# A change to a kernel

A Trainium2 kernel in raw Bass. Each change is traced through the code before it is run; then its result is given, and at the end why.

## The inputs

From the reference program:

~~~python
D_MODEL = 1024
BATCH = 1
SEQ = 128
DEPTH = 2
DEC_BATCH = 1
DEC_SEQ = 128
PAST_LEN = 128
GRID_W = 64
MIX_WIDTH = D_MODEL
DA_HEADS = 4
DA_QK = 64
DA_V = 2 * DA_QK
DA_WIDTH = DA_HEADS * DA_V
NA_HEADS = 4
NA_DIM = 64
NA_WIDTH = NA_HEADS * NA_DIM
NA_ROWS = 8
NA_COLS = 16
NA_QBLOCK = 16
NA_KBAND = 2 * NA_COLS
POOL_WINDOWS = (2, 4, 8, 16)
POOL_CH = 64
POOL_WIDTH = len(POOL_WINDOWS) * POOL_CH
IN_COLS = 3 * DA_WIDTH + 3 * NA_WIDTH + POOL_WIDTH
ROPE_THETA = 10000.0
Q_BLOCK = 128
N_EXPERTS = 64
TOP_K = 8
N_GROUPS = 8
TOPK_GROUPS = 4
EXPERT_DIM = 256
SHARED_DIM = 256
ROUTED_SCALE = 2.5
EPS = 1e-6
NEG = -1e30
kernel_name = 'hybrid_diffattn_natten_pool_moe_prefix_step'
_drawn_inputs = setup_inputs
def setup_inputs(seed: int = 0) -> dict:
    key = jax.random.key(seed)
    ks = iter(jax.random.split(key, 40))
    D = D_MODEL
    def nrm(shape, s):
        return jax.random.normal(next(ks), shape, jnp.float32) * s
    return {
        'x_prompt': nrm((BATCH, SEQ, D), 1.0),
        'x_sample': nrm((DEC_BATCH, DEC_SEQ, D), 1.0),
        'cache_diff_k': nrm((DEC_BATCH, DEPTH, PAST_LEN, DA_HEADS, 2 * DA_QK), 1.0),
        'cache_diff_v': nrm((DEC_BATCH, DEPTH, PAST_LEN, DA_HEADS, DA_V), 1.0),
        'cache_na_k': nrm((DEC_BATCH, DEPTH, PAST_LEN, NA_HEADS, NA_DIM), 1.0),
        'cache_na_v': nrm((DEC_BATCH, DEPTH, PAST_LEN, NA_HEADS, NA_DIM), 1.0),
        'c': nrm((DEC_BATCH, D), 1.0),
        'c_ctx': nrm((D,), 1.0),
        'w_ada': nrm((DEPTH, D, 6 * D), 0.5 * D ** -0.5),
        'b_ada': nrm((DEPTH, 6 * D), 0.02),
        'g_pre_mix': 1.0 + nrm((DEPTH, D), 0.02),
        'g_post_mix': 1.0 + nrm((DEPTH, D), 0.02),
        'g_pre_ffn': 1.0 + nrm((DEPTH, D), 0.02),
        'g_post_ffn': 1.0 + nrm((DEPTH, D), 0.02),
        'w_in': nrm((DEPTH, D, IN_COLS), D ** -0.5),
        'w_out': nrm((DEPTH, MIX_WIDTH, D), MIX_WIDTH ** -0.5),
        'diff_lambda': nrm((DEPTH, 4, DA_QK), 0.1),
        'g_diff': 1.0 + nrm((DEPTH, DA_V), 0.02),
        'na_bias': nrm((DEPTH, NA_HEADS, 2 * NA_ROWS - 1, 2 * NA_COLS - 1), 0.1),
        'pool_w': nrm((DEPTH, len(POOL_WINDOWS), POOL_CH, POOL_CH), POOL_CH ** -0.5),
        'pool_scale': 1.0 + nrm((DEPTH, POOL_WIDTH), 0.02),
        'w_router': nrm((DEPTH, D, N_EXPERTS), D ** -0.5),
        'b_router': nrm((DEPTH, N_EXPERTS), 0.01),
        'w_gate': nrm((DEPTH, N_EXPERTS, D, EXPERT_DIM), D ** -0.5),
        'w_up': nrm((DEPTH, N_EXPERTS, D, EXPERT_DIM), D ** -0.5),
        'w_down': nrm((DEPTH, N_EXPERTS, EXPERT_DIM, D), EXPERT_DIM ** -0.5),
        'ws_gate': nrm((DEPTH, D, SHARED_DIM), D ** -0.5),
        'ws_up': nrm((DEPTH, D, SHARED_DIM), D ** -0.5),
        'ws_down': nrm((DEPTH, SHARED_DIM, D), SHARED_DIM ** -0.5),
    }
def setup_inputs(seed=0):
    import zlib
    import numpy as np
    out = dict(_drawn_inputs(seed))
    spreads = {}
    factors = {'g_post_ffn': 3.71, 'na_bias': 5.89, 'pool_scale': 3.372}
    for name, (base, spread) in spreads.items():
        noise = np.random.default_rng([zlib.crc32(name.encode()), seed]).standard_normal(out[name].shape)
        drawn = base * np.exp(spread * noise) if base else spread * noise
        out[name] = __import__('jax').numpy.asarray(drawn.astype(out[name].dtype))
    for name, factor in factors.items():
        out[name] = (out[name] * factor).astype(out[name].dtype)
    return out
~~~

## The kernel

This version passes the check below. Parts that the changes do not touch are left out, as marked.

~~~python
import math
from contextlib import ExitStack
import numpy as np
import concourse.bass as bass
from concourse import mybir
D = 1024
DEPTH = 2
T = 128
NG = 2
PAST = 128
P = 128
KT = D // P
DA_H, DA_QK, DA_V = 4, 64, 128
DA_W = DA_H * DA_V
NA_H, NA_DIM = 4, 64
NA_W = NA_H * NA_DIM
NA_ROWS, NA_COLS, GRID_W = 8, 16, 64
WINDOWS = (2, 4, 8, 16)
POOL_CH = 64
IN_COLS = 3 * DA_W + 3 * NA_W + len(WINDOWS) * POOL_CH
NA_AT = 3 * DA_W
POOL_AT = NA_AT + 3 * NA_W
N_EXP, F = 64, 256
FT = F // P
N_EXP_GROUPS, TOP_GROUPS = 8, 4
ROUTED_SCALE = 2.5
EPS = 1e-6
NEG = -1e30
HALF = 512
SLOTS = 64
PAIRS = N_EXP // 2
ROUNDS = NG * T // SLOTS
VISITS = PAIRS * ROUNDS
NULL = VISITS
BIG = 3e38
ADA = 6
ITEM = 12288
GU, DN = 4096, 8192
BLOCK, RING = 4096, 6
QUARTER = D // 4
BCAST = NG * 4
EARLY = 2
ADA_IN_ATTENTION = (((2, 1), (2, 1)), ((1, 0), (1, 0)))
ADA_AFTER_OUT = (1, 1)
def ada_order(layer):
    out = [("ada", layer, i, a) for i in range(3 if layer else EARLY, ADA) for a in range(2)]
    if layer + 1 < DEPTH:
        out += [("ada", layer + 1, i, a) for i in range(3) for a in range(2)]
    return out
def blocks_before_experts(layer):
    first = [("ada", 0, i, a) for i in range(EARLY) for a in range(2)] if layer == 0 else []
    ada = ada_order(layer)
    n = len(ada) - 2 * ADA_AFTER_OUT[layer]
    assert n == 2 * sum(sum(g) for g in ADA_IN_ATTENTION[layer])
    def split(name, parts):
        return [b for k in range(parts) for b in ((name, k), ("hi", name, k))]
    return first + [("spare", 0), ("spare", 1)] + split("in", 5) + ada[:n] + split("out", 2) + ada[n:] + [("shared_gu",), ("shared_dn",)]
STATIC = [blocks_before_experts(l) for l in range(DEPTH)]
FIRST_BLOCK = [sum(len(b) for b in STATIC[:l]) for l in range(DEPTH)]
SPLIT = [(l, b[1:]) for l, blocks in enumerate(STATIC) for b in blocks if b[0] == "hi"]
VECTORS = [b for blocks in STATIC for b in blocks if b[0] == "ada"]
PAIR_AT = [(FIRST_BLOCK[l] + len(STATIC[l])) % RING for l in range(DEPTH)]
assert all(p % 3 == 0 for p in PAIR_AT)
def const_layout():
    at, where = 0, {}
    for name, n in (("ident", P), ("cos", 64), ("sin", 32), ("band", 4 * P), ("before", 64),
                    ("slot", SLOTS), ("row", 1), ("visit", VISITS), ("earlier", P), ("minus_half", 4)):
        where[name] = (at, n)
        at += n
    return where, at
def program(nc, io):
    f32, f32r, bf16, i32 = mybir.dt.float32, mybir.dt.float32r, mybir.dt.bfloat16, mybir.dt.int32
    ALU, ACT, AX = mybir.AluOpType, mybir.ActivationFunctionType, mybir.AxisListType
# ... lines 74 to 76 left out
    def sb(name, shape, dt=f32, at=None):
        size = int(np.prod(shape[1:])) * (2 if dt == bf16 else 4)
        size = (size + 31) // 32 * 32
        start = cursor[0] if at is None else at
        if at is None:
            cursor[0] += size
        assert start + size <= 229344, (name, start + size)
        return nc.alloc_sbuf_tensor_at(name, shape, dt, offset=start)
    W = sb("weights", [P, 2 * ITEM])
# ... lines 86 to 106 left out
    earlier = sb("earlier", [P, P], bf16)
    ones = sb("ones", [P, P], bf16)
    ident16 = sb("ident16", [P, P], bf16)
# ... lines 110 to 112 left out
    U = sb("U", [P, NG, IN_COLS])
# ... lines 114 to 131 left out
    def comb_of(g):
        K = T * (1 + g)
        return U[:, g, 0:DA_H * K].rearrange("p (h k) -> p h k", h=DA_H)
    cursor[0] = shared_region
    x3 = sb("x_parts", [P, NG, 3, KT, P], bf16)
    xgT_at = cursor[0]
    xgT = sb("gathered", [P, 2, KT, P])
    pick = sb("pick", [P, 2, NG, 2 * SLOTS + 8], bf16)
# ... lines 140 to 147 left out
    RK = sb("slot_of", [P, NG, 2 * (VISITS + 1)])
# ... lines 149 to 180 left out
    C = {k: const[:, a:a + n] for k, (a, n) in where.items()}
    ident = C["ident"]
    ctx = ExitStack()
    with ctx:
        PS = ctx.enter_context(nc.psum_tensor("PS", [P, 8, HALF], f32))
        def sem(name):
            return ctx.enter_context(nc.semaphore(name))
# ... lines 188 to 214 left out
        LOOP = ("picked", "ga_mm", "xg_a", "xg_d", "gu_mm", "silu_done", "hid_done", "ht_mm", "hidT_done",
                "put_mm", "slots_done", "down_mm", "yhi_done", "ylo_done", "sc_mm",
                "gu_in0", "gu_in1", "dn_in0", "dn_in1")
        L = [{n: sem(f"{n}_{l}") for n in LOOP} for l in range(DEPTH)]
        block = ctx.enter_context(nc.Block())
        def rows(w):
            return w.rearrange("(p j) n -> p (j n)", p=P)
        def pair_at(l, buf):
            return (PAIR_AT[l] + 3 * buf) % RING * BLOCK
        def use_block(engine, layer, what):
            k = next(FIRST_BLOCK[l] + b.index(what) for l, b in enumerate(STATIC) if what in b and layer in (None, l))
            at = ring_of(k)
            engine.wait_ge(block_in[at], 16 * loads_of(k))
            return W[:, at * BLOCK:(at + 1) * BLOCK]
        def ring_of(k):
            return k % RING
        def loads_of(k):
            every = [b for layer in STATIC for b in layer]
            return sum({"shared_gu": 2, "hi": 0, "spare": 0}.get(every[m][0], 1) for m in range(k % RING, k + 1, RING))
        def block_done(engine, k):
# ... lines 235 to 249 left out
            else:
                engine.wait_ge(shd_mm, l + 1)
        def split_block(l, name, part):
            m = SPLIT.index((l, (name, part)))
            k = FIRST_BLOCK[l] + STATIC[l].index((name, part))
            at, hi = ring_of(k) * BLOCK, ring_of(k + 1) * BLOCK
            return m, k, W[:, at:at + BLOCK], Wr[:, at:at + BLOCK], Wr[:, hi:hi + BLOCK]
        def load_pair(sp, l, buf, expert, names=("w_gate", "w_up", "w_down")):
            at = pair_at(l, buf)
            gu = W[:, at:at + 2 * GU].rearrange("p (e g n) -> p e g n", e=2, g=2)
            dn = W[:, at + DN:at + ITEM].rearrange("p (e n) -> p e n", e=2)
            for name in names:
                dst, done = {"w_gate": (gu[:, :, 0, :], "gu_in"), "w_up": (gu[:, :, 1, :], "gu_in"), "w_down": (dn, "dn_in")}[name]
                src = io[name][l, bass.ds(expert, 2), :, :].rearrange("e (p j) n -> p e (j n)", p=P)
                sp.dma_start(dst, src).then_inc(L[l][f"{done}{buf}"], 16)
        @block.sync
        def _(sp):
            sp.dma_start(c_in[:, 0, :], io["c_ctx"].rearrange("(p j) -> p j", p=P)).then_inc(c_loaded, 16)
            sp.dma_start(c_in[:, 1, :], io["c"][0, :].rearrange("(p j) -> p j", p=P)).then_inc(c_loaded, 16)
            for l in range(DEPTH):
                for m, what in enumerate(STATIC[l]):
                    k = FIRST_BLOCK[l] + m
                    at = ring_of(k)
                    if l and m in (0, 5):
                        sp.wait_ge(*((L[l - 1]["gu_mm"], count) if m == 0 else (L[l - 1]["down_mm"], count * 2)))
                        sp.sem_inc(sp_passed, 1)
                    if what[0] in ("hi", "spare"):
# ... lines 277 to 280 left out
                    def cols(name, layer, a, n):
                        return io[name][layer].rearrange("(p j) n -> p j n", p=P)[:, :, a:a + n]
# ... lines 283 to 309 left out
                with sp.Fori(2, count, 2) as i:
                    for b in range(2):
                        visit = sp.value_load(visits[0:1, bass.ds(i + b, 1)], min_val=0, max_val=NULL)
                        expert = sp.snap((visit & (PAIRS - 1)) * 2)
                        sp.wait_ge(L[l]["gu_mm"], i + (b - 1))
                        sp.sem_inc(sp_passed, 1)
                        load_pair(sp, l, b, expert, ("w_gate", "w_up"))
# ... lines 317 to 325 left out
        def _(pool):
            broadcasts, steps = [0], [0]
            def idle():
                if broadcasts[0]:
                    pool.wait_ge(bcast, broadcasts[0])
                if steps[0]:
                    pool.wait_ge(pool_step, steps[0])
            def step(ins):
                ins.then_inc(pool_step, 1)
                steps[0] += 1
            def broadcast(part, k):
                idle()
                for g in range(NG):
                    for q in range(4):
                        nc.gpsimd.partition_broadcast(mb[:, k, g, q * QUARTER:(q + 1) * QUARTER],
                                                      modv[32 * q:32 * q + 1, 3 * part + k, g, :]).then_inc(bcast, 1)
                        broadcasts[0] += 1
            def root(q):
                idle()
                for g in range(NG):
                    pool.wait_ge(squares, NG * q + g + 1)
                    step(nc.gpsimd.tensor_scalar(rstd[:, g:g + 1], ss[:, g:g + 1], EPS, None, ALU.add))
                    pool.wait_ge(pool_step, steps[0])
                    nc.gpsimd.tensor_tensor(rstd[:, g:g + 1], rstd[:, g:g + 1], C["minus_half"][:, 0:1], ALU.pow).then_inc(rstd_ready, 1)
                pool.wait_ge(rstd_ready, NG * (q + 1))
            def root_of_heads(n):
                idle()
                pool.wait_ge(oa_ms, n)
                nc.gpsimd.tensor_tensor(rstd[:, 4:8], rstd[:, 4:8], C["minus_half"], ALU.pow).then_inc(oa_rstd, 1)
                pool.wait_ge(oa_rstd, n)
# ... lines 356 to 362 left out
            for l in range(DEPTH):
                def small(dst, src):
                    pool.dma_start(dst, src).then_inc(small_in, 16)
# ... lines 366 to 375 left out
                small(lam4[:, :, :], io["diff_lambda"][l].partition_broadcast(P))
                pool.dma_start(wr[:, :, :], rows(io["w_router"][l]).rearrange("p (j e) -> p j e", j=KT)).then_inc(router_in, 16)
                pool.dma_start(brt[:, :], io["b_router"][l].partition_broadcast(P)).then_inc(router_in, 16)
                pool.wait_ge(u_d, 5 * l + 2)
# ... lines 380 to 427 left out
        def _(pe):
            mm = nc.tensor.matmul
            def transpose_rows(g, banks):
                for j in range(KT):
                    src = h[:, g, :].rearrange("t (p j) -> t j p", j=KT)[:, j, :]
                    last = nc.tensor.transpose(PS[:, banks + j // 4, (j % 4) * P:(j % 4 + 1) * P], src, ident)
                last.then_inc(tr_mm, 1)
            def hT_wait(r, g):
                pe.wait_ge(hT_a, NG * r + g + 1)
                pe.wait_ge(hT_d, NG * r + g + 1)
            def attention(l, g):
                n = NG * l + g + 1
                K = T * (1 + g)
# ... lines 441 to 470 left out
                def other_scores():
                    for hh in range(NA_H // 2):
                        for par in range(2):
                            r0 = 64 * par
                            col = hh * K
                            last = mm(PS[:, 5 + par, col:col + T], qkT[r0:r0 + 64, 8 + hh, :], qkT[r0:r0 + 64, 10 + hh, :], start=True, stop=True)
                            if g:
                                last = mm(PS[:, 5 + par, col + T:col + K], qkT[r0:r0 + 64, 8 + hh, :], cacheT[r0:r0 + 64, 4 + hh, :], start=True, stop=True)
                    last.then_inc(ns_mm, 1)
# ... lines 480 to 520 left out
                last.then_inc(npv_mm, 1)
            def split_product(l, name, part, r, banks, done):
                m, k, _, lo, hi = split_block(l, name, part)
                pe.wait_ge(w_high, m + 1)
# ... lines 525 to 541 left out
            last_in = {}
            def modulate(halves, bank):
                if bank in last_in:
                    pe.wait_ge(mod_ready, last_in[bank])
                started[0] += 1
                last_in[bank] = started[0]
# ... lines 548 to 556 left out
            def modulation(l, n, banks):
                for k in range(n):
                    modulate([pending[l].pop(0) for _ in range(2)], banks[k])
# ... lines 560 to 562 left out
            for l in range(DEPTH):
                S = L[l]
# ... lines 565 to 599 left out
                for g in range(NG):
                    for j in range(KT):
                        last = mm(PS[:, 7, g * N_EXP:(g + 1) * N_EXP], hT[:, j, g, :], wr[:, j, :], start=j == 0, stop=j == KT - 1)
                last.then_inc(rlog_mm, 1)
                wsg = use_block(pe, l, ("shared_gu",)).rearrange("p (g j n) -> p g j n", g=2, j=KT)
                for g in range(NG):
                    for j in range(KT):
                        last = mm(PS[:, 4 + g, :].rearrange("p (a n) -> p a n", a=2), hT[:, j, g, :], wsg[:, :, j, :],
                                  start=j == 0, stop=j == KT - 1)
                    last.then_inc(sh_mm, 1)
                    if g == 0:
                        pe.wait_ge(mask_ready, l + 1)
                        mm(PS[:, 7, 128:192], earlier[:, :], maskb[:, 0, :], start=True, stop=True)
                        mm(PS[:, 7, 192:256], earlier[:, :], maskb[:, 1, :], start=True, stop=False)
                        mm(PS[:, 7, 192:256], ones[:, :], maskb[:, 0, :], start=False, stop=True)
                        mm(PS[:, 7, 256:320], ones[:, :], maskb[:, 0, :], start=True, stop=False)
                        mm(PS[:, 7, 256:320], ones[:, :], maskb[:, 1, :], start=False, stop=True).then_inc(rank_mm, 1)
                pe.wait_ge(sh_hid, NG * (l + 1))
                for g in range(NG):
                    for j in range(FT):
                        src = shid[:, g, :].rearrange("t (p j) -> t j p", j=FT)[:, j, :]
                        last = nc.tensor.transpose(PS[:, 6, (2 * g + j) * P:(2 * g + j + 1) * P], src, ident)
                last.then_inc(sht_mm, 1)
                pe.wait_ge(item_ready, l + 1)
                mm(PS[0:1, 7, 320:448], item[:, 0:1], ident, start=True, stop=True).then_inc(item_mm, 1)
                pe.wait_ge(shT_ready, l + 1)
                wsd = use_block(pe, l, ("shared_dn",))
                for g in range(NG):
                    for n in range(2):
                        for j in range(FT):
                            last = mm(PS[:, 2 * g + n, :], shT[:, g, j, :],
                                      wsd[:, j * D + n * HALF:j * D + (n + 1) * HALF],
                                      start=j == 0, stop=j == FT - 1, skip_group_check=True)
                last.then_inc(shd_mm, 1)
                def gather(u, half):
                    for j in range(4):
                        jj = 4 * half + j
                        for g in range(NG):
                            for part in range(3):
                                last = mm(PS[:, 5, j * P:(j + 1) * P], x3[:, g, part, jj, :], pick[:, u % 2, g, 0:P],
                                          start=(g, part) == (0, 0), stop=(g, part) == (1, 2), skip_group_check=True)
                    last.then_inc(S["ga_mm"], 1)
                def scatter_prep(u):
                    for g in range(NG):
                        nc.tensor.transpose(PS[:, 6, 64 * g:64 * (g + 1)].bitcast(bf16), pick[:, u % 2, g, 0:P], ident16[:, :])
                    for g in range(NG):
                        last = mm(PS[:, 6, 128:134], pick[:, u % 2, g, 0:P], pick[:, u % 2, g, P:P + 6],
                                  start=g == 0, stop=g == NG - 1, skip_group_check=True)
                    last.then_inc(S["put_mm"], 1)
                def scatter(u):
                    for g in range(NG):
                        for part, y in enumerate((yhi, ylo)):
                            for n in range(2):
                                last = mm(PS[:, 2 * g + n, :], put[:, u % 2, g * T:(g + 1) * T], y[:, n * HALF:(n + 1) * HALF],
                                          start=False, stop=False, skip_group_check=True)
                    last.then_inc(S["sc_mm"], 1)
                def gate_up(b, js):
                    w = W[:, pair_at(l, b):pair_at(l, b) + 2 * GU].rearrange("p (e g j n) -> p e g j n", e=2, g=2, j=KT)
                    for j in js:
                        for e in range(2):
                            last = mm(PS[64 * e:64 * e + 64, 4, :].rearrange("p (a n) -> p a n", a=2),
                                      xgT[:, b, j, 64 * e:64 * e + 64], w[:, e, :, j, :],
                                      start=j == 0, stop=j == KT - 1, skip_group_check=True)
                    return last
                def visit(i, b):
                    pe.wait_ge(S[f"gu_in{b}"], i * 16 + 32)
                    pe.wait_ge(S["xg_a"], i + (b + 1))
                    pe.wait_ge(S["xg_d"], i + (b + 1))
                    pe.wait_ge(S["ylo_done"], i * 2 + (2 * b + 2))
                    gate_up(b, range(4))
                    pe.wait_ge(S["xg_a"], i + (b + 2))
                    gather(b + 1, 1)
                    gate_up(b, range(4, KT)).then_inc(S["gu_mm"], 1)
                    pe.wait_ge(S["slots_done"], i + (b + 1))
                    scatter(b + 1)
                    scatter_prep(b + 1)
                    pe.wait_ge(S["hid_done"], i + (b + 1))
                    for j in range(FT):
                        src = hid[:, :].rearrange("t (p j) -> t j p", j=FT)[:, j, :]
                        last = nc.tensor.transpose(PS[:, 7, j * P:(j + 1) * P], src, ident)
                    last.then_inc(S["ht_mm"], 1)
                    pe.wait_ge(S["hidT_done"], i + (b + 1))
                    pe.wait_ge(S["slots_done"], i + (b + 2))
                    pe.wait_ge(S[f"dn_in{b}"], i * 8 + 16)
                    w = W[:, pair_at(l, b) + DN:pair_at(l, b) + ITEM].rearrange("p (e j n) -> p e j n", e=2, j=FT)
                    for n, bank in enumerate((6, 4)):
                        for j in range(FT):
                            for e in range(2):
                                last = mm(PS[64 * e:64 * e + 64, bank, :], hidT[:, j, 64 * e:64 * e + 64],
                                          w[:, e, j, n * HALF:(n + 1) * HALF], start=j == 0, stop=j == FT - 1,
                                          skip_group_check=True)
                        last.then_inc(S["down_mm"], 1)
                    pe.wait_ge(S["picked"], i + (b + 3))
                    pe.wait_ge(S["xg_d"], i + (b + 2))
                    gather(b, 0)
                pe.wait_ge(x3_ready, NG * (l + 1))
                pe.wait_ge(table_ready, l + 1)
                pe.wait_ge(shT_ready, l + 1)
                count = pe.value_load(n_visits[0:1, 0:1], min_val=PAIRS, max_val=VISITS)
                pe.wait_ge(S["picked"], 1)
                gather(0, 0)
                scatter_prep(0)
                pe.wait_ge(S["xg_a"], 1)
                gather(0, 1)
                pe.wait_ge(S["picked"], 2)
                pe.wait_ge(S["xg_d"], 1)
                gather(1, 0)
                with pe.Fori(0, count, 2) as i:
                    for b in range(2):
                        visit(i, b)
                pe.wait_ge(S["ylo_done"], count * 2 + 2)
                scatter(1)
                pe.wait_ge(S["sc_mm"], count + 1)
                mm(PS[0:1, 7, 0:1], ident[:, 0:1], ident[:, 0:1], start=True, stop=True).then_inc(acc_done, 1)
        @block.scalar
        def _(act):
            run = nc.scalar.activation
            def rows_out(r):
                for g in range(NG):
                    act.wait_ge(tr_mm, NG * r + g + 1)
                    run(hT[:, 0:4, g, :], PS[:, 2 * g, :].rearrange("p (j t) -> p j t", j=4), ACT.Copy).then_inc(hT_a, 1)
            def high_rows(r):
                for g in range(NG):
                    act.wait_ge(tr_mm, NG * r + g + 1)
                    for b in range(2):
                        last = run(hThi[:, 4 * b:4 * b + 4, g, :], PS[:, 2 * g + b, :].rearrange("p (j t) -> p j t", j=4), ACT.Copy)
                    last.then_inc(hT_a, 1)
            def high_weights(l, name, part):
                m, k, w, _, hi = split_block(l, name, part)
                if k + 1 - RING >= FIRST_BLOCK[l]:
                    block_done(act, k + 1 - RING)
                act.wait_ge(block_in[ring_of(k)], 16 * loads_of(k))
                run(hi, w, ACT.Copy).then_inc(w_high, 1)
            def norm_squares(src, ready=None, count=0):
                for g in range(NG):
                    if ready is not None:
                        act.wait_ge(ready, count + g + 1)
                    run(h[:, g, :], src(g), ACT.Square, scale=D ** -0.5, accum_out=ss[:, g:g + 1]).then_inc(squares, 1)
            def attention(l, g):
                n = NG * l + g + 1
                K, nb = T * (1 + g), 1 + g
                act.wait_ge(qk_mm, n)
                run(qkT[:, 0:4, :], PS[:, 0, :].rearrange("p (k t) -> p k t", k=4), ACT.Copy)
                run(qkT[:, 8:12, :], PS[:, 2, :].rearrange("p (k t) -> p k t", k=4), ACT.Copy).then_inc(qk_a, 1)
                act.wait_ge(pt_mm, n)
                run(pooledT, PS[:, 2, 0:256].rearrange("p (w t) -> p w t", w=2), ACT.Copy).then_inc(pt_ready, 1)
                act.wait_ge(sd_max, n)
                if g == 0:
                    act.wait_ge(rope_done, l + 1)
                for k in range(8):
                    src = PS[:, 3 + k // 4, (k % 4) * K:(k % 4 + 1) * K] if g == 0 else PS[:, 3 + k // 2, (k % 2) * K:(k % 2 + 1) * K]
                    last = run(probs[:, k, 0:K], src, ACT.Exp, bias=nm[:, k:k + 1], scale=DA_QK ** -0.5, accum_out=rs[:, k:k + 1])
                last.then_inc(sd_exp, 1)
                act.wait_ge(wt_mm, n)
                run(wT[:, 0:4, :], PS[:, 0, :].rearrange("p (k t) -> p k t", k=4), ACT.Copy).then_inc(wt_a, 1)
                act.wait_ge(ns_max, n)
                for k in range(NA_H):
# ... lines 757 to 760 left out
                act.wait_ge(pv_mm, n)
                run(sq, PS[:, 2, :], ACT.Square).then_inc(oa_sq, 1)
                act.wait_ge(nwt_mm, n)
                run(wT[:, 0:4, :], PS[:, 3, :].rearrange("p (k t) -> p k t", k=4), ACT.Copy).then_inc(nwt_a, 1)
            act.wait_ge(c_loaded, 32)
            run(silu_c[:, :, :], c_in[:, :, :], ACT.Silu).then_inc(c_silu, 1)
            for l in range(DEPTH):
                S = L[l]
# ... lines 769 to 776 left out
                act.wait_ge(lam_e_in, l + 1)
                run(nlam[:, 2:4], nlam[:, 2:4], ACT.Exp).then_inc(lam_e, 1)
                for n in range(5):
                    act.wait_ge(u_mm, 10 * l + 2 * n + 1)
                    run(U[:, 0, n * HALF:(n + 1) * HALF], PS[:, (4 + 2 * n) % 8, :], ACT.Copy).then_inc(u_a, 1)
                    if n < 3:
                        high_weights(l, "in", n + 2)
                act.wait_ge(ct_mm, l + 1)
                run(cacheT[:, 0:4, :], PS[:, 6, :].rearrange("p (k t) -> p k t", k=4), ACT.Copy)
                run(cacheT[:, 4:6, :], PS[:, 7, 0:256].rearrange("p (k t) -> p k t", k=2), ACT.Copy).then_inc(ct_ready, 1)
                attention(l, 0)
                attention(l, 1)
# ... lines 789 to 794 left out
                rows_out(3 * l + 2)
                act.wait_ge(rlog_mm, l + 1)
                run(s_[:, :, :], PS[:, 7, 0:NG * N_EXP].rearrange("p (g e) -> p g e", g=NG), ACT.Sigmoid).then_inc(s_ready, 1)
                act.wait_ge(kv_out, 64 * (l + 1))
                for g in range(NG):
                    run(x3[:, g, 0, :, :], h[:, g, :].rearrange("t (p j) -> t j p", j=KT), ACT.Copy).then_inc(x_hi, 1)
                for g in range(NG):
                    act.wait_ge(sh_mm, NG * l + g + 1)
                    run(ssilu[:, g, :], PS[:, 4 + g, 0:F], ACT.Sigmoid).then_inc(sh_silu, 1)
                for g in range(NG):
                    act.wait_ge(x_rest, NG * l + g + 1)
                    run(x3[:, g, 1, :, :], h[:, g, :].rearrange("t (p j) -> t j p", j=KT), ACT.Copy).then_inc(x_mid, 1)
                act.wait_ge(sht_mm, l + 1)
                run(shT[:, :, :, :], PS[:, 6, :].rearrange("p (g j t) -> p g j t", g=NG, j=FT), ACT.Copy).then_inc(shT_ready, 1)
                def gathered(b, half):
                    return xgT[:, b, 4 * half:4 * half + 4, :], PS[:, 5, :].rearrange("p (j s) -> p j s", j=4)
                act.wait_ge(table_ready, l + 1)
                run(silu[:, 0:P], ident, ACT.Silu).then_inc(act_step, 1)
                act.wait_ge(act_step, l + 1)
                count = act.value_load(n_visits[0:1, 0:1], min_val=PAIRS, max_val=VISITS)
                act.wait_ge(S["ga_mm"], 1)
                run(*gathered(0, 0), ACT.Copy).then_inc(S["xg_a"], 1)
                act.wait_ge(S["ga_mm"], 3)
                run(*gathered(1, 0), ACT.Copy).then_inc(S["xg_a"], 1)
                with act.Fori(0, count, 2) as i:
                    for b in range(2):
                        act.wait_ge(S["gu_mm"], i + (b + 1))
                        run(silu[:, :], PS[:, 4, 0:F], ACT.Silu).then_inc(S["silu_done"], 1)
                        act.wait_ge(S["ht_mm"], i + (b + 1))
                        run(hidT[:, :, :], PS[:, 7, 0:F].rearrange("p (j s) -> p j s", j=FT), ACT.Copy).then_inc(S["hidT_done"], 1)
                        for n, bank in enumerate((6, 4)):
                            act.wait_ge(S["down_mm"], i * 2 + (2 * b + n + 1))
                            run(yhi[:, n * HALF:(n + 1) * HALF], PS[:, bank, :], ACT.Copy).then_inc(S["yhi_done"], 1)
                        act.wait_ge(S["ga_mm"], i * 2 + (2 * b + 5))
                        run(*gathered(b, 0), ACT.Copy).then_inc(S["xg_a"], 1)
                act.wait_ge(acc_done, l + 1)
                norm_squares(lambda g: PS[:, 2 * g:2 * g + 2, :].rearrange("p a n -> p (a n)"))
        @block.vector
        def _(dve):
            v = nc.vector
            steps = [0]
            def step(ins):
                ins.then_inc(dve_step, 1)
                steps[0] += 1
            def settled():
                dve.wait_ge(dve_step, steps[0])
            def rows_out(r):
                for g in range(NG):
                    dve.wait_ge(tr_mm, NG * r + g + 1)
                    v.tensor_copy(hT[:, 4:8, g, :], PS[:, 2 * g + 1, :].rearrange("p (j t) -> p j t", j=4)).then_inc(hT_d, 1)
            def low_rows(r):
                for g in range(NG):
                    dve.wait_ge(hT_a, NG * r + g + 1)
                    for b in range(2):
                        js = slice(4 * b, 4 * b + 4)
                        last = v.tensor_tensor(hTlo[:, js, g, :], PS[:, 2 * g + b, :].rearrange("p (j t) -> p j t", j=4),
                                               hThi[:, js, g, :].bitcast(f32), ALU.subtract)
                    last.then_inc(hT_d, 1)
            def low_weights(l, name, part):
                m, _, w, lo, hi = split_block(l, name, part)
                dve.wait_ge(w_high, m + 1)
                v.tensor_tensor(lo, w, hi.bitcast(f32), ALU.subtract).then_inc(w_low, 1)
            vectors = [0]
            def finish_vector(bank):
                m = vectors[0]
                vectors[0] += 1
# ... lines 861 to 866 left out
                dve.wait_ge(ada_mm, 2 * m + 2)
                step(v.tensor_tensor(raw[:, :], PS[:, bank, 0:QUARTER], vec[:, 0, :], ALU.add))
                settled()
                if i % 3:
                    step(v.scalar_tensor_tensor(raw[:, :], raw[:, :], float(i % 3 == 1), vec[:, 1, :], ALU.add, ALU.mult))
                    settled()
                for g in range(NG):
                    last = v.stream_shuffle(modv[:, i, g, :], raw[:, :], [16 * g + ADA * layer + i] * 32)
                last.then_inc(mod_ready, 1)
            def pre_norm(q, bcasts):
                for g in range(NG):
                    dve.wait_ge(rstd_ready, NG * q + g + 1)
                    dve.wait_ge(bcast, bcasts)
                    step(v.scalar_tensor_tensor(h[:, g, :], x[:, g, :], rstd[:, g:g + 1], mb[:, 1, g, :], ALU.mult, ALU.mult))
                    settled()
                    v.tensor_tensor(h[:, g, :], h[:, g, :], mb[:, 0, g, :], ALU.add).then_inc(h_ready, 1)
            def post_norm(q, src, bcasts):
                for g in range(NG):
                    dve.wait_ge(rstd_ready, NG * q + g + 1)
                    dve.wait_ge(bcast, bcasts)
                    step(v.scalar_tensor_tensor(h[:, g, :], src(g), rstd[:, g:g + 1], mb[:, 2, g, :], ALU.mult, ALU.mult))
                    settled()
                    v.tensor_tensor(x[:, g, :], x[:, g, :], h[:, g, :], ALU.add).then_inc(resid, 1)
            def attention(l, g):
                n = NG * l + g + 1
# ... lines 892 to 936 left out
                settled()
                v.tensor_scalar(rstd[:, 4:8], ss[:, 4:8], 1.0 / DA_V, EPS, ALU.mult, ALU.add).then_inc(oa_ms, 1)
                if ADA_IN_ATTENTION[l][g][1] > 0:
                    finish_vector(7)
# ... lines 941 to 956 left out
            v.tensor_copy(cb[:, :, :, :],
                          silu_c[:, :, :].rearrange("p g j -> p j g").unsqueeze(3).to_broadcast([P, KT, NG, 16])).then_inc(c_cols, 1)
            dve.wait_ge(const_in, 16)
            v.tensor_copy(earlier[:, :], C["earlier"]).then_inc(consts16, 1)
            v.tensor_copy(ident16[:, :], ident).then_inc(consts16, 1)
            v.memset(ones[:, :], 1.0).then_inc(consts16, 1)
            for bank in range(EARLY):
                finish_vector(bank)
            for l in range(DEPTH):
                S = L[l]
# ... lines 967 to 973 left out
                settled()
                v.tensor_reduce(nlam[:, 2:4], pairs[:, :, 0, :], AX.X, ALU.add).then_inc(lam_e_in, 1)
                dve.wait_ge(lam_e, l + 1)
                step(v.tensor_tensor(nlam[:, 1:2], nlam[:, 3:4], nlam[:, 2:3], ALU.subtract))
# ... lines 978 to 1050 left out
                for g in range(NG):
                    dve.wait_ge(x_hi, NG * l + g + 1)
                    blocks = h[:, g, :].rearrange("t (p j) -> t j p", j=KT)
                    v.tensor_tensor(blocks, blocks, x3[:, g, 0, :, :], ALU.subtract).then_inc(x_rest, 1)
                def shared_hidden(g):
                    dve.wait_ge(sh_silu, NG * l + g + 1)
                    step(v.tensor_tensor(ssilu[:, g, :], PS[:, 4 + g, 0:F], ssilu[:, g, :], ALU.mult))
                    settled()
                    v.tensor_tensor(shid[:, g, :], PS[:, 4 + g, F:2 * F], ssilu[:, g, :], ALU.mult).then_inc(sh_hid, 1)
                shared_hidden(0)
                dve.wait_ge(rank_mm, l + 1)
                step(v.scalar_tensor_tensor(rk[:, :, :], PS[:, 7, 128:256].rearrange("p (g e) -> p g e", g=NG), 1000.0,
                                            maskf[:, :, :], ALU.add, ALU.mult))
                step(v.tensor_reduce(nmx[:, :], PS[:, 7, 256:320].rearrange("p (a b) -> p a b", b=2), AX.X, ALU.max))
                step(v.memset(RK[:, :, 2 * VISITS:], -1000.0))
                settled()
                for r in range(ROUNDS):
                    step(v.tensor_scalar(RK[:, :, r * N_EXP:(r + 1) * N_EXP], rk[:, :, :], -1000.0 - SLOTS * r, None, ALU.add))
                    step(v.tensor_scalar(act_[:, r * PAIRS:(r + 1) * PAIRS], nmx[:, :], SLOTS * r - 0.5, None, ALU.is_gt))
                settled()
                step(v.tensor_tensor_scan(incl[:, :], ones[:, :], act_[:, :], 0.0, ALU.mult, ALU.add))
                settled()
                step(v.tensor_tensor(pos[:, :], incl[:, :], act_[:, :], ALU.subtract))
# ... lines 1074 to 1078 left out
                settled()
                step(v.tensor_reduce(item[:, 2:3], pos[:, :], AX.X, ALU.add))
                settled()
                v.tensor_tensor(item[:, 0:1], item[:, 1:2], item[:, 2:3], ALU.add).then_inc(item_ready, 1)
                shared_hidden(1)
                for g in range(NG):
                    dve.wait_ge(x_mid, NG * l + g + 1)
                    blocks = h[:, g, :].rearrange("t (p j) -> t j p", j=KT)
                    v.tensor_tensor(x3[:, g, 2, :, :], blocks, x3[:, g, 1, :, :], ALU.subtract).then_inc(x3_ready, 1)
                step(v.tensor_scalar(n_visits[0:1, 0:1], incl[0:1, VISITS - 1:VISITS], 1.0, None, ALU.add))
                settled()
                step(v.tensor_scalar(n_visits[0:1, 0:1], n_visits[0:1, 0:1], 1, 1, ALU.logical_shift_right, ALU.logical_shift_left))
# ... lines 1091 to 1095 left out
                for n in range(2):
                    v.memset(ylo[:, n * HALF:(n + 1) * HALF].bitcast(f32), 0.0).then_inc(S["ylo_done"], 1)
                dve.wait_ge(item_mm, l + 1)
                step(v.tensor_copy(visits[0:1, 0:VISITS], PS[0:1, 7, 320:448]))
                settled()
                v.sem_inc(table_ready, 1)
                def choose(u, visit):
                    slots = RK[:, :, bass.ds(visit * 2, 2)].unsqueeze(3).to_broadcast([P, NG, 2, SLOTS])
                    iota = C["slot"].unsqueeze(1).unsqueeze(1).to_broadcast([P, NG, 2, SLOTS])
                    v.tensor_tensor(pick[:, u % 2, :, 0:P].rearrange("p g (e s) -> p g e s", e=2), iota, slots, ALU.is_equal)
                    pair = visit & (PAIRS - 1)
                    v.tensor_copy(pick[:, u % 2, :, P:P + 6],
                                  G3[:, :, :, :].rearrange("p g e k -> p g (e k)")[:, :, bass.ds(pair * 6, 6)]).then_inc(S["picked"], 1)
                def slots_of(u):
                    v.tensor_copy(put[:, u % 2, :].rearrange("p (g t) -> p g t", g=NG),
                                  PS[:, 6, 0:128].rearrange("p (g t) -> p g t", g=NG).bitcast(bf16))
                    for e in range(2):
                        last = v.tensor_reduce(slot_gate[64 * e:64 * e + 64, u % 2:u % 2 + 1],
                                               PS[64 * e:64 * e + 64, 6, 128 + 3 * e:131 + 3 * e], AX.X, ALU.add)
                    last.then_inc(S["slots_done"], 1)
                count = dve.value_load(n_visits[0:1, 0:1], min_val=PAIRS, max_val=VISITS)
                choose(0, 0)
                choose(1, 1)
                dve.wait_ge(S["put_mm"], 1)
                slots_of(0)
                dve.wait_ge(S["ga_mm"], 2)
                v.tensor_copy(xgT[:, 0, 4:8, :], PS[:, 5, :].rearrange("p (j s) -> p j s", j=4)).then_inc(S["xg_d"], 1)
                with dve.Fori(0, count, 2) as i:
                    for b in range(2):
                        visit = dve.value_load(visits[0:1, bass.ds(i + (b + 2), 1)], min_val=0, max_val=NULL)
                        dve.wait_ge(S["ga_mm"], i * 2 + (2 * b + 4))
                        v.tensor_copy(xgT[:, 1 - b, 4:8, :], PS[:, 5, :].rearrange("p (j s) -> p j s", j=4)).then_inc(S["xg_d"], 1)
                        dve.wait_ge(S["silu_done"], i + (b + 1))
                        dve.wait_ge(S["slots_done"], i + (b + 1))
                        v.scalar_tensor_tensor(hid[:, :], PS[:, 4, F:2 * F], slot_gate[:, b:b + 1], silu[:, :], ALU.mult, ALU.mult)\
                            .then_inc(S["hid_done"], 1)
                        dve.wait_ge(S["put_mm"], i + (b + 2))
                        slots_of(b + 1)
                        choose(b, visit)
                        for n, bank in enumerate((6, 4)):
                            dve.wait_ge(S["yhi_done"], i * 2 + (2 * b + n + 1))
                            cols = slice(n * HALF, (n + 1) * HALF)
                            v.tensor_tensor(ylo[:, cols], PS[:, bank, :], yhi[:, cols].bitcast(f32), ALU.subtract).then_inc(S["ylo_done"], 1)
                post_norm(4 * l + 3, lambda g: PS[:, 2 * g:2 * g + 2, :].rearrange("p a n -> p (a n)"), BCAST * ADA * (l + 1))
OUTPUTS = (("y_prompt", (1, T, D)), ("y_sample", (1, T, D)), ("new_diff_k", (1, DEPTH, T, DA_H, 2 * DA_QK)),
           ("new_diff_v", (1, DEPTH, T, DA_H, DA_V)), ("new_na_k", (1, DEPTH, T, NA_H, NA_DIM)),
           ("new_na_v", (1, DEPTH, T, NA_H, NA_DIM)))
PASSED = ("x_prompt", "x_sample", "cache_diff_k", "cache_diff_v", "cache_na_k", "cache_na_v", "c", "c_ctx", "w_ada",
          "w_in", "w_out", "diff_lambda", "g_diff", "pool_w", "pool_scale", "w_router", "b_router",
          "w_gate", "w_up", "w_down", "ws_gate", "ws_up", "ws_down")
def constants():
    where, n = const_layout()
    out = np.zeros((P, n), np.float32)
    def put(name, a):
        at, m = where[name]
        out[:, at:at + m] = np.asarray(a, np.float32).reshape(P, m)
# ... lines 1152 to 1169 left out
    put("earlier", t[:, None] < t[None, :])
    return out
def bias_grid(na_bias):
    t = np.arange(T)
    r, c = t // GRID_W, t % GRID_W
    start = np.clip(c - NA_COLS // 2, 0, GRID_W - NA_COLS)
    inside = (c[None, :] >= start[:, None]) & (c[None, :] < start[:, None] + NA_COLS)
    off_r = r[None, :] - r[:, None] + NA_ROWS - 1
    off_c = np.clip(c[None, :] - c[:, None] + NA_COLS - 1, 0, 2 * NA_COLS - 2)
    grid = na_bias[:, :, off_r, off_c]
    grid = np.where(inside, grid, np.float32(NEG))[:, [0, 2, 1, 3]]
    return np.ascontiguousarray(grid.transpose(0, 2, 1, 3))
def kernel(**inputs):
    import concourse.bacc as bacc
# ... lines 1184 to 1197 left out
    io = {k: nc.dram_tensor(f"in_{k}", v.shape, mybir.dt.from_np(v.dtype), kind="ExternalInput").ap() for k, v in arrays.items()}
    for name, shape in OUTPUTS:
        io[name] = nc.dram_tensor(f"out_{name}", shape, mybir.dt.float32, kind="ExternalOutput").ap()
# ... lines 1201 to 1204 left out
~~~

## The check

Each version is built for the chip and then run in the instruction-level simulator with its race detector on. The run must end, and the outputs must be finite and agree with the reference within bounds. A version can fail by a data race, a semaphore race, a deadlock, NaN or inf, wrong values, a read of memory that it has not written, or a refusal by the build. The simulator fills memory that was never written with NaN and refuses most reads of bytes that still belong to an earlier tile.

## Change 1, to the kernel above

~~~diff
--- before.py
+++ after.py
@@ -636,14 +636,14 @@
                         jj = 4 * half + j
                         for g in range(NG):
                             for part in range(3):
-                                last = mm(PS[:, 5, j * P:(j + 1) * P], x3[:, g, part, jj, :], pick[:, u % 2, g, 0:P],
+                                last = mm(PS[:, 5 + half, j * P:(j + 1) * P], x3[:, g, part, jj, :], pick[:, u % 2, g, 0:P],
                                           start=(g, part) == (0, 0), stop=(g, part) == (1, 2), skip_group_check=True)
                     last.then_inc(S["ga_mm"], 1)
                 def scatter_prep(u):
                     for g in range(NG):
-                        nc.tensor.transpose(PS[:, 6, 64 * g:64 * (g + 1)].bitcast(bf16), pick[:, u % 2, g, 0:P], ident16[:, :])
+                        nc.tensor.transpose(PS[:, 7, F + 64 * g:F + 64 * (g + 1)].bitcast(bf16), pick[:, u % 2, g, 0:P], ident16[:, :])
                     for g in range(NG):
-                        last = mm(PS[:, 6, 128:134], pick[:, u % 2, g, 0:P], pick[:, u % 2, g, P:P + 6],
+                        last = mm(PS[:, 7, F + 128:F + 134], pick[:, u % 2, g, 0:P], pick[:, u % 2, g, P:P + 6],
                                   start=g == 0, stop=g == NG - 1, skip_group_check=True)
                     last.then_inc(S["put_mm"], 1)
                 def scatter(u):
@@ -653,57 +653,51 @@
                                 last = mm(PS[:, 2 * g + n, :], put[:, u % 2, g * T:(g + 1) * T], y[:, n * HALF:(n + 1) * HALF],
                                           start=False, stop=False, skip_group_check=True)
                     last.then_inc(S["sc_mm"], 1)
-                def gate_up(b, js):
+                def gate_up(b):
                     w = W[:, pair_at(l, b):pair_at(l, b) + 2 * GU].rearrange("p (e g j n) -> p e g j n", e=2, g=2, j=KT)
-                    for j in js:
+                    for j in range(KT):
                         for e in range(2):
                             last = mm(PS[64 * e:64 * e + 64, 4, :].rearrange("p (a n) -> p a n", a=2),
                                       xgT[:, b, j, 64 * e:64 * e + 64], w[:, e, :, j, :],
                                       start=j == 0, stop=j == KT - 1, skip_group_check=True)
-                    return last
+                    last.then_inc(S["gu_mm"], 1)
                 def visit(i, b):
                     pe.wait_ge(S[f"gu_in{b}"], i * 16 + 32)
                     pe.wait_ge(S["xg_a"], i + (b + 1))
                     pe.wait_ge(S["xg_d"], i + (b + 1))
+                    gate_up(b)
+                    pe.wait_ge(S["picked"], i + (b + 2))
                     pe.wait_ge(S["ylo_done"], i * 2 + (2 * b + 2))
-                    gate_up(b, range(4))
-                    pe.wait_ge(S["xg_a"], i + (b + 2))
-                    gather(b + 1, 1)
-                    gate_up(b, range(4, KT)).then_inc(S["gu_mm"], 1)
-                    pe.wait_ge(S["slots_done"], i + (b + 1))
-                    scatter(b + 1)
-                    scatter_prep(b + 1)
+                    for half in range(2):
+                        gather(b + 1, half)
                     pe.wait_ge(S["hid_done"], i + (b + 1))
                     for j in range(FT):
                         src = hid[:, :].rearrange("t (p j) -> t j p", j=FT)[:, j, :]
                         last = nc.tensor.transpose(PS[:, 7, j * P:(j + 1) * P], src, ident)
                     last.then_inc(S["ht_mm"], 1)
+                    pe.wait_ge(S["slots_done"], i + (b + 1))
+                    scatter(b + 1)
+                    scatter_prep(b + 1)
                     pe.wait_ge(S["hidT_done"], i + (b + 1))
-                    pe.wait_ge(S["slots_done"], i + (b + 2))
+                    pe.wait_ge(S["xg_a"], i + (b + 2))
+                    pe.wait_ge(S["xg_d"], i + (b + 2))
                     pe.wait_ge(S[f"dn_in{b}"], i * 8 + 16)
                     w = W[:, pair_at(l, b) + DN:pair_at(l, b) + ITEM].rearrange("p (e j n) -> p e j n", e=2, j=FT)
-                    for n, bank in enumerate((6, 4)):
+                    for n, bank in enumerate((6, 5)):
                         for j in range(FT):
                             for e in range(2):
                                 last = mm(PS[64 * e:64 * e + 64, bank, :], hidT[:, j, 64 * e:64 * e + 64],
                                           w[:, e, j, n * HALF:(n + 1) * HALF], start=j == 0, stop=j == FT - 1,
                                           skip_group_check=True)
                         last.then_inc(S["down_mm"], 1)
-                    pe.wait_ge(S["picked"], i + (b + 3))
-                    pe.wait_ge(S["xg_d"], i + (b + 2))
-                    gather(b, 0)
                 pe.wait_ge(x3_ready, NG * (l + 1))
                 pe.wait_ge(table_ready, l + 1)
                 pe.wait_ge(shT_ready, l + 1)
                 count = pe.value_load(n_visits[0:1, 0:1], min_val=PAIRS, max_val=VISITS)
                 pe.wait_ge(S["picked"], 1)
-                gather(0, 0)
+                for half in range(2):
+                    gather(0, half)
                 scatter_prep(0)
-                pe.wait_ge(S["xg_a"], 1)
-                gather(0, 1)
-                pe.wait_ge(S["picked"], 2)
-                pe.wait_ge(S["xg_d"], 1)
-                gather(1, 0)
                 with pe.Fori(0, count, 2) as i:
                     for b in range(2):
                         visit(i, b)
@@ -807,26 +801,24 @@
                 act.wait_ge(sht_mm, l + 1)
                 run(shT[:, :, :, :], PS[:, 6, :].rearrange("p (g j t) -> p g j t", g=NG, j=FT), ACT.Copy).then_inc(shT_ready, 1)
                 def gathered(b, half):
-                    return xgT[:, b, 4 * half:4 * half + 4, :], PS[:, 5, :].rearrange("p (j s) -> p j s", j=4)
+                    return xgT[:, b, 4 * half:4 * half + 4, :], PS[:, 5 + half, :].rearrange("p (j s) -> p j s", j=4)
                 act.wait_ge(table_ready, l + 1)
                 run(silu[:, 0:P], ident, ACT.Silu).then_inc(act_step, 1)
                 act.wait_ge(act_step, l + 1)
                 count = act.value_load(n_visits[0:1, 0:1], min_val=PAIRS, max_val=VISITS)
                 act.wait_ge(S["ga_mm"], 1)
                 run(*gathered(0, 0), ACT.Copy).then_inc(S["xg_a"], 1)
-                act.wait_ge(S["ga_mm"], 3)
-                run(*gathered(1, 0), ACT.Copy).then_inc(S["xg_a"], 1)
                 with act.Fori(0, count, 2) as i:
                     for b in range(2):
                         act.wait_ge(S["gu_mm"], i + (b + 1))
                         run(silu[:, :], PS[:, 4, 0:F], ACT.Silu).then_inc(S["silu_done"], 1)
+                        act.wait_ge(S["ga_mm"], i * 2 + (2 * b + 3))
+                        run(*gathered(1 - b, 0), ACT.Copy).then_inc(S["xg_a"], 1)
                         act.wait_ge(S["ht_mm"], i + (b + 1))
                         run(hidT[:, :, :], PS[:, 7, 0:F].rearrange("p (j s) -> p j s", j=FT), ACT.Copy).then_inc(S["hidT_done"], 1)
-                        for n, bank in enumerate((6, 4)):
+                        for n, bank in enumerate((6, 5)):
                             act.wait_ge(S["down_mm"], i * 2 + (2 * b + n + 1))
                             run(yhi[:, n * HALF:(n + 1) * HALF], PS[:, bank, :], ACT.Copy).then_inc(S["yhi_done"], 1)
-                        act.wait_ge(S["ga_mm"], i * 2 + (2 * b + 5))
-                        run(*gathered(b, 0), ACT.Copy).then_inc(S["xg_a"], 1)
                 act.wait_ge(acc_done, l + 1)
                 norm_squares(lambda g: PS[:, 2 * g:2 * g + 2, :].rearrange("p a n -> p (a n)"))
         @block.vector
@@ -1108,10 +1100,10 @@
                                   G3[:, :, :, :].rearrange("p g e k -> p g (e k)")[:, :, bass.ds(pair * 6, 6)]).then_inc(S["picked"], 1)
                 def slots_of(u):
                     v.tensor_copy(put[:, u % 2, :].rearrange("p (g t) -> p g t", g=NG),
-                                  PS[:, 6, 0:128].rearrange("p (g t) -> p g t", g=NG).bitcast(bf16))
+                                  PS[:, 7, F:F + 128].rearrange("p (g t) -> p g t", g=NG).bitcast(bf16))
                     for e in range(2):
                         last = v.tensor_reduce(slot_gate[64 * e:64 * e + 64, u % 2:u % 2 + 1],
-                                               PS[64 * e:64 * e + 64, 6, 128 + 3 * e:131 + 3 * e], AX.X, ALU.add)
+                                               PS[64 * e:64 * e + 64, 7, F + 128 + 3 * e:F + 131 + 3 * e], AX.X, ALU.add)
                     last.then_inc(S["slots_done"], 1)
                 count = dve.value_load(n_visits[0:1, 0:1], min_val=PAIRS, max_val=VISITS)
                 choose(0, 0)
@@ -1119,20 +1111,20 @@
                 dve.wait_ge(S["put_mm"], 1)
                 slots_of(0)
                 dve.wait_ge(S["ga_mm"], 2)
-                v.tensor_copy(xgT[:, 0, 4:8, :], PS[:, 5, :].rearrange("p (j s) -> p j s", j=4)).then_inc(S["xg_d"], 1)
+                v.tensor_copy(xgT[:, 0, 4:8, :], PS[:, 6, :].rearrange("p (j s) -> p j s", j=4)).then_inc(S["xg_d"], 1)
                 with dve.Fori(0, count, 2) as i:
                     for b in range(2):
                         visit = dve.value_load(visits[0:1, bass.ds(i + (b + 2), 1)], min_val=0, max_val=NULL)
-                        dve.wait_ge(S["ga_mm"], i * 2 + (2 * b + 4))
-                        v.tensor_copy(xgT[:, 1 - b, 4:8, :], PS[:, 5, :].rearrange("p (j s) -> p j s", j=4)).then_inc(S["xg_d"], 1)
                         dve.wait_ge(S["silu_done"], i + (b + 1))
                         dve.wait_ge(S["slots_done"], i + (b + 1))
                         v.scalar_tensor_tensor(hid[:, :], PS[:, 4, F:2 * F], slot_gate[:, b:b + 1], silu[:, :], ALU.mult, ALU.mult)\
                             .then_inc(S["hid_done"], 1)
+                        dve.wait_ge(S["ga_mm"], i * 2 + (2 * b + 4))
+                        v.tensor_copy(xgT[:, 1 - b, 4:8, :], PS[:, 6, :].rearrange("p (j s) -> p j s", j=4)).then_inc(S["xg_d"], 1)
                         dve.wait_ge(S["put_mm"], i + (b + 2))
                         slots_of(b + 1)
                         choose(b, visit)
-                        for n, bank in enumerate((6, 4)):
+                        for n, bank in enumerate((6, 5)):
                             dve.wait_ge(S["yhi_done"], i * 2 + (2 * b + n + 1))
                             cols = slice(n * HALF, (n + 1) * HALF)
                             v.tensor_tensor(ylo[:, cols], PS[:, bank, :], yhi[:, cols].bitcast(f32), ALU.subtract).then_inc(S["ylo_done"], 1)
~~~

### Trace

1. The diff, in order.
 - `gather`: half 0 goes to PSUM bank 5 and half 1 to bank 6.
 - `scatter_prep`: moves from bank 6 to bank 7, columns 256:384 (transposes) and 384:390 (gates).
 - `gate_up`: all eight j in one run on bank 4, incrementing `gu_mm`.
 - `visit`: both gathers follow `gate_up`. The `hid` transposes come before `scatter` and `scatter_prep`. The down products use banks 6 and 5, and the trailing `gather(b, 0)` goes.
 - PE prologue: `gather(0, 0)`, `gather(0, 1)`, `scatter_prep(0)`.
 - ACT: reads bank 5 + half, has one prologue copy, and copies `gathered(1 - b, 0)` before `hidT`.
 - DVE: `slots_of` reads bank 7, the xgT copy reads bank 6 after `hid`, and `ylo` uses banks 6 and 5.

2. Gather counts. The prologue gives `ga_mm` = 2, and visit k adds 2k+3 and 2k+4. ACT waits 2k+3 (3, 5, 7) and DVE waits 2k+4 (4, 6, 8). `xg_a` and `xg_d` are 1 after the prologue and k+2 after visit k's copies. `gate_up` of visit k waits for k+1 on both. At k=0 that is 1, and at the last visit, count-1, it is count, supplied by visit count-2. The counts meet.

3. Does a copy overwrite xgT under its reader? Visit k writes xgT[1-b], last read by `gate_up` of visit k-1. The copies wait on gathers that PE issues after it, and the Trainium skill's TensorE page says matmuls complete in program order. Closed.

4. `pick`. Gather of item k+1 waits `picked` k+2; DVE has 2 after the prologue and k+3 after visit k. `choose(b, visit)` overwrites pick[b] only after `put_mm` k+2. The readers of the old pick[b] were visit k-1's gather and prep, which PE ran earlier. Closed by `dve.wait_ge(S["put_mm"], i + (b + 2))`.

5. Bank 4 lost its `ylo_done` wait before `gate_up`. Can visit k overwrite silu's or hid's source? In visit k-1 PE waited `hid_done` k, which follows the DVE read of columns F:2F. That DVE read had waited on `silu_done` k, which follows ACT's read. The down products no longer use bank 4. For visit 0, `sh_hid` covers the shared readers. Closed by the `hid_done` wait.
 The buffer `silu` is rewritten only after `gu_mm` k+1, which follows the same wait.

6. Banks 5 and 6 at the gathers. The last readers are `yhi` and `ylo` of visit k-1. PE waits `ylo_done` 2k+2: 2 at k=0 from the two memsets, 4 at k=1, 2·count at the last. Before the down products it waits `xg_a` and `xg_d` k+2, so both copies are out. In the prologue bank 6 was read by ACT for shT, closed by `shT_ready`, and bank 5 by the shared stage, closed by `sh_hid`.

7. `put`, `yhi`, `ylo`. `scatter(b + 1)` reads the previous visit's put slot. It needs y of visit k-1, covered by `ylo_done` 2k+2, and put, covered by `slots_done` k+1. `slots_of(b + 1)` rewrites that slot only after `put_mm` k+2, behind the scatter. ACT rewrites `yhi` after `down_mm`, also behind it. The initial fill of put[1] is in unprinted lines (1091 to 1095) that the diff leaves alone.

8. Can it hang? PE at visit k needs `picked` and `ylo_done` from visit k-1, then `hid_done`. DVE issues `hid` before it waits for gathers, and ACT needs only `gu_mm`. ACT's gather copy precedes its `ht_mm` wait, and PE has issued those gathers before the transposes. `hidT_done`, `xg_a` and `xg_d` then arrive. The final waits are `ylo_done` 2·count+2 and `sc_mm` count+1, both met. No cycle.

9. Bank 7 in the prologue. `scatter_prep(0)` covers columns 256:390, and DVE read columns 320:448 for `visits`. `settled()` precedes `table_ready`, for which PE waits. Closed.

10. Bank 7 inside a visit. PE issues the `hid` transposes into columns 0:256 and increments `ht_mm`. It then waits only `slots_done` k+1, scatters into banks 0 to 3, and `scatter_prep` writes 256:390. Meanwhile ACT waits `ht_mm` k+1 and reads `PS[:, 7, 0:F]`. Does anything make PE wait for that read? `slots_done` k+1 came from DVE in visit k-1 (the prologue for k=0), so it was already met. `pe.wait_ge(S["hidT_done"], ...)` stands after `scatter_prep(b + 1)`. No other wait on ACT lies between. At k=0: `ht_mm`=1, `slots_done` already 1, prep writes bank 7, and `hidT_done`=1 is awaited only later.
 The columns are disjoint, so no byte is shared. The Trainium skill's PSUM page says two engines must not touch one bank and quadrant at once, even at disjoint columns, and both accesses cover all quadrants. This pair is unordered.

11. A second pair on the same bank: DVE's `slots_of` reads columns 256:390 after `put_mm` k+2, while ACT's `hidT` read waits only for `ht_mm`. Neither waits for the other. The same page counts read against read as a collision.

12. Does timing hide it? Eight 512-column scatter matmuls stand between `ht_mm` and the prep, which is longer than ACT's 256-column copy. An actual overlap is therefore unlikely if ACT starts promptly. That is distance, not an order. A detector judging only overlapping instants or shared bytes could stay silent.

13. Other bank 7 pairs. The next visit's transposes follow `hid_done`, which DVE issues after its `slots_done` wait, so they are ordered after `slots_of`. The start flag of the gate matmul clears bits across bank 7, but the hid transposes accumulate nothing. Shapes and dtypes are kept: 64 fp32 columns viewed as 128 bf16 per g, ending at column 390 of 512.

14. Weighing. Counts, buffers and values hold, and there is no deadlock. What remains is bank 7, with ACT's `hidT` read unordered against PE's prep writes and DVE's `slots_of`, in every visit from the first. The forecast is a PSUM bank conflict reported as a data race. The real doubt is that the scatter keeps the accesses apart in time and their bytes are disjoint.

Verdict before the run: it fails with a data race (chance of passing: 42 in 100).

### Result

The version failed with a data race.

~~~text
PsumBankConflict: PSUM bank conflict (core 0): Activation READ(PS) and the earlier PE WRITE(PS) both use PSUM bank 7, partitions 0-31, and nothing orders them: the earlier instruction is PE instruction #982 and engine Activation is only synchronized with PE instructions through #970.
Prior Instruction I-1860 :  PE Matmult out=[dt.float32@PS_set+3968:[[4096, 128], [1, 6]]] in=[dt.bfloat16@pick_91_set+536:[[544, 128], [1, 6]], dt.bfloat16@pick_91_set+408:[[544, 128], [1, 128]]] start_tensor_calc=False stop_tensor_calc=True tile_size=(128, 128) tile_position=(0, 0)  update:S[put_mm_0]++1
Current Instruction I-3220 : ACT Activation wait:S[ht_mm_0]>=R[Activation_tmp_3209] out=[dt.float32@hiddenT_97_set:[[256, 128], [1, 256]]] in=[dt.float32@PS_set+3584:[[4096, 128], [1, 256]], 0, 1, 0] func=ActivationFunctionType.Copy  update:S[hidT_done_0]++1
~~~

## Trying a fix

Step 10's pair: PE #982, the `put_mm` gate matmul at 3968 = 7·512 + 384, against ACT's `hidT` read at 3584, ordered only through PE #970. PE must await `hidT_done` before `scatter_prep(b + 1)`; through `put_mm` that also orders step 11's `slots_of`.

~~~diff
--- before.py
+++ after.py
@@ -678,6 +678,6 @@
                     pe.wait_ge(S["slots_done"], i + (b + 1))
                     scatter(b + 1)
+                    pe.wait_ge(S["hidT_done"], i + (b + 1))
                     scatter_prep(b + 1)
-                    pe.wait_ge(S["hidT_done"], i + (b + 1))
                     pe.wait_ge(S["xg_a"], i + (b + 2))
                     pe.wait_ge(S["xg_d"], i + (b + 2))
~~~

The prep writes now follow ACT's bank 7 read, and `slots_of` follows them through `put_mm`. The moved wait adds no cycle: in visit k ACT needs for that read only `gu_mm` k+1, `ga_mm` 2k+3 and `ht_mm` k+1, all already issued by PE. Counts and values stay as they were, and the next transposes remain behind `slots_of` through `hid_done`. The remaining risk is another bank pair, or one resting on left-out lines, that the first report hid. Chance of passing: 90 in 100.

The patched version passed the check.

The run confirms that awaiting `hidT_done` before `scatter_prep(b + 1)` removes the reported conflict; the patched version was not run on a chip. It cures the fault. The scatter may still overlap ACT's `hidT` copy, but the prep no longer may. The cause's "PE must await" is too strong: a bank that no other engine is reading then would also serve, given its own waits.

## Why change 1 failed

The Trainium skill's PSUM page decides the case: two engines may not touch one bank and quadrant at once, and disjoint columns do not help. In the earlier passing kernel the prep used bank 6 and stood before the `hid` transposes, so bank 7 held no prep. `hidT_done` and `slots_done` then guarded the down products.

On a chip an overlap would raise PSUM_COLLISION and can return wrong data, by that page.

The trace in hindsight. The forecast was right, and step 10 decided it. The result settles the doubt of step 12: the detector reports disjoint columns and asks for an order, not an overlap in time. Step 11's second pair was also unordered by the printed waits, though no message names it. In the patched version `slots_of` waits for `put_mm`, which PE now raises only after `hidT_done`. Step 7 left the first fill of `put[1]` to lines left out, and said so.

To carry over. When a change moves a PSUM scratch area into a bank that another engine reads or writes, look for an order, by a wait or a chain of waits, between each two accesses by different engines to the same quadrant of that bank, even at disjoint columns, and check on which side of the new write each existing wait stands.
